# A change to a kernel

A Trainium2 kernel in Tile. Each change is traced through the code before it is run; then its result is given, and at the end why.

## The inputs

From the reference program:

~~~python
D_MODEL = 1024
BATCH = 1
SEQ = 1024
DEPTH = 1
N_HEADS_A = 4
HEAD_QK = 64
HEAD_V = 2 * HEAD_QK
ATTN_WIDTH = N_HEADS_A * HEAD_V
Q_BLOCK = 128
CONV_WIDTH = 512
CONV_KERNEL = 31
Q_COLS = N_HEADS_A * 2 * HEAD_QK
K_COLS = N_HEADS_A * 2 * HEAD_QK
V_COLS = ATTN_WIDTH
GLU_COLS = 2 * CONV_WIDTH
GATE_COLS = 2 * D_MODEL
IN_COLS = Q_COLS + K_COLS + V_COLS + GLU_COLS + GATE_COLS
D_FF = ((8 * D_MODEL + 3 * 256 - 1) // (3 * 256)) * 256
N_BUCKETS = 32
MAX_EXACT = 16
MAX_DISTANCE = 128
EPS = 1e-6
NEG_INF = -1e30
kernel_name = 'hybrid_diffattn_conformer_adaln_block'
_first_inputs = setup_inputs
_narrow_inputs = setup_inputs
~~~

The reference program's inputs, by name, type and shape:

~~~text
x: float32 [1, 1024, 1024]
c: float32 [1, 1024]
w_ada: float32 [1, 1024, 6144]
b_ada: float32 [1, 6144]
norm1_g: float32 [1, 1024]
norm2_g: float32 [1, 1024]
final_g: float32 [1024]
w_in: float32 [1, 1024, 4608]
lambda_q1: float32 [1, 64]
lambda_k1: float32 [1, 64]
lambda_q2: float32 [1, 64]
lambda_k2: float32 [1, 64]
rel_bias: float32 [32, 4]
attn_sub_g: float32 [1, 128]
w_o_attn: float32 [1, 512, 1024]
conv_w: float32 [1, 31, 512]
conv_b: float32 [1, 512]
conv_ln_g: float32 [1, 512]
conv_ln_b: float32 [1, 512]
w_o_conv: float32 [1, 512, 1024]
b_o_conv: float32 [1, 1024]
w_out: float32 [1, 1024, 1024]
w_ffn_in: float32 [1, 1024, 5632]
w_ffn_out: float32 [1, 2816, 1024]
~~~

## The kernel

This version passes the check below. Parts that the changes do not touch are left out, as marked.

~~~python
import math
from contextlib import ExitStack
from functools import partial
import concourse.bass as bass
import concourse.tile as tile
from concourse import mybir
from concourse.masks import make_identity
from concourse._compat import with_exitstack
F32 = mybir.dt.float32
F32R = mybir.dt.float32r
AF = mybir.ActivationFunctionType
ALU = mybir.AluOpType
AX = mybir.AxisListType
P = 128
S = 1024
D = 1024
KD = D // P
KH = KD // 2
# ... lines 19 to 23 left out
NFF = DFF // P
# ... lines 25 to 27 left out
HB = 512
# ... lines 29 to 63 left out
OCH = False
WA = (0, 0, 0, 0, 4, 4, 5, 5, 7)
AO = (0, 0, 1, 0, 0, 0, 2, 0)
AW = ((1, 0, 0, 1, 0, 7, 3, 0), (0, 0, 0, 0, 0, 0, 0, 0))
NWB = 10
# ... lines 69 to 72 left out
GP = 3
# ... lines 74 to 81 left out
O_CB = 72
O_LNG = 76
# ... lines 84 to 89 left out
def tile_hybrid_block(ctx: ExitStack, tc: tile.TileContext, xT, vecs, cvec, lamv, relb, bsel, bmask, jrev,
# ... lines 91 to 110 left out
    V, A, T, G = Engine(nc.vector), Engine(nc.scalar), Engine(nc.tensor), nc.gpsimd
# ... lines 112 to 115 left out
    wp = ctx.enter_context(tc.tile_pool(name="wp", bufs=2))
    tp = ctx.enter_context(tc.tile_pool(name="tp", bufs=4))
    sp = ctx.enter_context(tc.tile_pool(name="sp", bufs=NSLOT))
    dp = ctx.enter_context(tc.tile_pool(name="dp", bufs=1, space=bass.MemoryType.DRAM))
    def slot(name, dt=F32):
        return sp.tile([P, S], dt, tag="s4", name=name)
    def t2(name, dt=F32):
        return tp.tile([P, HB], dt, tag="t2", name=name)
# ... lines 124 to 128 left out
    def hf_sl(hf):
        return slice(hf * HB, (hf + 1) * HB)
    def split_hi(dst, src, scale=1.0):
        return A.activation(dst, src, AF.Copy, scale=scale)
    def split(hi, lo, src):
        split_hi(hi, src)
        V.tensor_tensor(out=lo, in0=src, in1=hi.bitcast(F32), op=ALU.subtract)
    def modulate(hi, lo, tmp, x, rstd, scale, shift):
        V.scalar_tensor_tensor(out=tmp, in0=x, scalar=scale, in1=rstd, op0=ALU.mult, op1=ALU.mult)
        A.activation(hi, tmp, AF.Identity, bias=shift)
        V.scalar_tensor_tensor(out=lo, in0=tmp, scalar=shift, in1=hi.bitcast(F32), op0=ALU.add, op1=ALU.subtract)
    class Weights:
        def __init__(self, src, n, name):
            self.src, self.n, self.name = src, n, name
        def load(self):
            self.raw = wp.tile([P, D], F32, tag="wraw", name=f"wr_{self.name}")
            if len(self.src.shape) == 3:
                k = self.src.shape[0]
                nc.sync.dma_start(self.raw[:, :self.n].rearrange("p (a n) -> p a n", a=k),
                                  self.src.rearrange("a p n -> p a n"))
            else:
                nc.sync.dma_start(self.raw[:, :self.n], self.src)
        def high(self):
            self.hi = wp.tile([P, D], F32R, tag="whi", name=f"wh_{self.name}")
            split_hi(self.hi[:, :self.n], self.raw[:, :self.n])
        def low(self):
            self.lo = wp.tile([P, D], F32R, tag="wlo", name=f"wl_{self.name}")
            V.tensor_tensor(out=self.lo[:, :self.n], in0=self.raw[:, :self.n], in1=self.hi.bitcast(F32)[:, :self.n],
                            op=ALU.subtract)
# ... lines 158 to 175 left out
    def sum_squares(st, m, src, n=KD, dve=False, one=False):
        sq = t2("sq")[:, 0:st.shape[-1]]
        if dve:
            last = V.tensor_tensor(out=sq, in0=src, in1=src, op=ALU.mult)
        else:
            last = A.activation(sq, src, AF.Square)
# ... lines 182 to 190 left out
    def rstd_from(pss, scale, after=None, new=None):
        if after is not None:
            table("natural_log", after)
        rs = []
        for ps in pss:
            r = (new or t2)("rstd")[:, 0:ps.shape[-1]]
            rs.append(r)
            lns = A.activation(r, ps, AF.Ln, bias=eps, scale=scale)
        with tc.issue_after(lns.ins):
            for r in rs:
                A.activation(r, r, AF.Exp, scale=-0.5)
        return rs
    def col(g, k):
        return cols[:, g * KD + k:g * KD + k + 1]
    def ada_sum(g, k, ch, run=lambda f, *a, **kw: f(*a, **kw)):
        i = g * KD + k
        run(V.tensor_tensor_reduce, out=ch, in0=ch, in1=crow, scale=1.0, scalar=bada[:, i:i + 1], op0=ALU.mult,
            op1=ALU.add, accum_out=col(g, k))
# ... lines 209 to 213 left out
    def ada_fetch(pool, tag, bufs=1):
# ... lines 215 to 218 left out
    def ada_step(pool, n=1, fixed=False):
        for _ in range(n):
            if ada_in:
                (g, k), ch, tag = ada_in.pop(0)
                if fixed:
                    with tc.issue_after(V.last.ins):
                        ada_sum(g, k, ch)
                else:
                    ada_sum(g, k, ch)
                if pool is not None:
                    ada_fetch(pool, *tag)
    def conv_steps(p, n):
        cv.append(u[p])
        cw = O_CW + p * CONV
        bias = vec[:, O_CB + p:O_CB + p + 1]
        def tap(s):
            return vec[:, cw + CONV - 1 - s:cw + CONV - s]
        for a in range(S - n, -1, -n):
            src = u[p]
# ... lines 238 to 270 left out
    bsum = small[:, 12:12 + KH]
# ... lines 272 to 279 left out
        V.tensor_scalar(out=bada[:, g * KD:(g + 1) * KD], in0=bada[:, g * KD:(g + 1) * KD], scalar1=1.0, scalar2=None,
                        op0=ALU.add)
# ... lines 282 to 293 left out
        return psG.tile([P, HB], F32, tag="G", name=name)
    with tc.tile_pool(name="psS", bufs=2, space=bass.MemoryType.PSUM) as psS, \
            tc.tile_pool(name="psT", bufs=2, space=bass.MemoryType.PSUM) as psT:
        def bankT(name):
            return psT.tile([P, HB], F32, tag="T", name=name)
        def rms_stat(get, dve=False):
# ... lines 300 to 336 left out
        with tc.tile_pool(name="st", bufs=2) as st:
# ... lines 338 to 362 left out
                    raw = wp.tile([P, D], F32, tag="wraw", name="wqk")
# ... lines 364 to 382 left out
            for j in range(2):
                pe(T.matmul, bcs[j], ones[0:1, :], crow[0:1, hf_sl(j)], start=True, stop=True)
# ... lines 385 to 388 left out
            for k in range(KD):
                sq = t2("sq")
                sqs.append(sq)
                act(A.activation, sq, xs[k], AF.Square)
                if k in KS:
                    j = KS.index(k)
                    act(A.activation, crow[:, hf_sl(j)], bcs[j], AF.Silu)
                if 0 < k < KD - 1:
                    vec_(V.tensor_tensor, out=sqs[0], in0=sqs[0], in1=sq, op=ALU.add)
# ... lines 398 to 404 left out
            act(A.activation, r0, ps, AF.Ln, bias=eps, scale=1.0 / D)
            act(A.activation, r0, r0, AF.Exp, scale=-0.5)
# ... lines 407 to 410 left out
            hs = hf_sl(0)
            def xn(k):
                if k < KD:
                    vec_(V.tensor_tensor, out=xs[k], in0=xs[k], in1=r0, op=ALU.mult)
            def lo0(k):
                vec_(V.tensor_tensor, out=hlo[k][:, hs], in0=xs[k], in1=hhi[k].bitcast(F32)[:, hs], op=ALU.subtract)
# ... lines 417 to 421 left out
            for k in range(KD):
                act(A.activation, xs[k], xs[k], AF.Identity, bias=col(0, k), scale=col(1, k))
# ... lines 424 to 426 left out
                if k % 2 == 0 and k + 2 < KD:
                    wvr.append(wv_load(k + 2))
# ... lines 429 to 445 left out
                vt = [(slice(t * P, (t + 1) * P), vps[t // 2][:, hf_sl(t % 2)]) for t in range(4)]
# ... lines 447 to 453 left out
                for i in range(QS[k - 1] if k else 0, QS[k]):
                    ks = slice(i * P, (i + 1) * P)
                    for j, w in enumerate(wqk):
                        mm3(gps[j], w[0][:, ks], w[1][:, ks], hhi[i][:, 0:HB], hlo[i][:, 0:HB], i == 0, i == KD - 1)
                for i in range(len(xs1), X1[k]):
                    xs1.append(xtile(i, 1))
            vf.extend(slot(f"vf{h}") for h in range(H))
            for t in range(4):
                evac_v(vps[t // 2][:, hf_sl(t % 2)], t)
# ... lines 463 to 468 left out
            for k in range(KD):
                ks = slice(k * P, (k + 1) * P)
                for j, w in enumerate(wqk):
                    mm3(gps[j], w[0][:, ks], w[1][:, ks], hhi[k][:, HB:S], hlo[k][:, HB:S], k == 0, k == KD - 1)
                for t in range(4, 8):
                    tcs = slice(t * P, (t + 1) * P)
                    mm3(vps[t // 2 - 2][:, hf_sl(t % 2)], hhi[k][:, tcs], hlo[k][:, tcs], wvh[k], wvl[k],
# ... lines 476 to 478 left out
            for t in range(4, 8):
                evac_v(vps[t // 2 - 2][:, hf_sl(t % 2)], t)
# ... lines 481 to 486 left out
        for j in range(2):
            V.tensor_tensor(out=lt[:, 2 * j, :], in0=lt[:, 2 * j, :], in1=lt[:, 2 * j + 1, :], op=ALU.mult)
            V.tensor_reduce(out=le[:, j:j + 1], in_=lt[:, 2 * j, :], axis=AX.X, op=ALU.add)
        A.activation(le, le, AF.Exp)
        V.tensor_tensor(out=nlam, in0=le[:, 0:1], in1=le[:, 1:2], op=ALU.subtract)
        V.tensor_scalar(out=nlam, in0=nlam, scalar1=LAM_INIT, scalar2=-1.0, op0=ALU.add, op1=ALU.mult)
        V.tensor_scalar(out=g08, in0=vec[:, O_SUBG:O_SUBG + 1], scalar1=(1.0 - LAM_INIT) * 2.0 ** -32, scalar2=None,
                        op0=ALU.mult)
# ... lines 495 to 502 left out
        V.tensor_tensor(out=bm[:H, 0:384], in0=bps[:H, 0:384], in1=bm[:H, 0:384], op=ALU.add)
# ... lines 504 to 516 left out
        class Proj:
            def __init__(self, col, begin, evac):
                self.begin, self.evac = begin, evac
                self.w = Weights(w_in[col], D, f"in{col}")
            def step(self, s):
# ... lines 522 to 527 left out
                mm3(self.ps, self.w.hi[:, ks], self.w.lo[:, ks], hhi[k][:, hf_sl(hf)], hlo[k][:, hf_sl(hf)],
# ... lines 529 to 531 left out
        def copy_half(ps, t, hf):
            A.activation(t[:, hf_sl(hf)], ps, AF.Copy)
# ... lines 534 to 545 left out
        def lin_proj(p):
            def begin():
                u.append(slot(f"u{p}"))
# ... lines 549 to 555 left out
        def ga_proj(m):
            def begin():
                y.append(slot(f"y{m}"))
# ... lines 559 to 565 left out
        def project(n):
            for _ in range(n):
# ... lines 568 to 570 left out
                if i + 1 < len(work):
                    nxt = work[i + 1].w
                    if s_ == WL[0]:
                        nxt.load()
                    if s_ == WL[1]:
                        nxt.high()
                    if s_ == WL[2]:
                        nxt.low()
                work[i].step(s_)
                pos[:] = (i, s_ + 1) if s_ < 2 * KD - 1 else (i + 1, 0)
        class Softmax:
            def __init__(self, h, i, qk):
                self.h, self.i, self.qk, self.n = h, i, qk, (i + 1) * P
                st = tp.tile([P, 16], F32, tag="mn", name="mn", bufs=4)
                self.mn, self.ls = st[:, 0:4], st[:, 4:6]
# ... lines 586 to 588 left out
            def scores(self, j, ps):
                q, kd, kl = self.qk[0][j], self.qk[1][j], self.qk[2][j]
                qs = slice(self.i * P, (self.i + 1) * P)
                for c0 in range(0, self.n, HB):
                    cs = slice(c0, min(self.n, c0 + HB))
                    T.matmul(ps[:, cs], q[:, qs], kd[:, cs], start=True, stop=False)
                    T.matmul(ps[:, cs], q[:, qs], kl[:, cs], start=False, stop=True)
            def softmax(self, j, ps, e):
                mn, n, w0 = self.mn, self.n, self.w0
                init = mn[:, 2 + j:3 + j] if self.i >= 2 else 3.0e38
                V.tensor_tensor_reduce(out=ps[:, w0:n], in0=ps[:, w0:n], in1=self.bw, scale=1.0, scalar=init,
                                       op0=ALU.add, op1=ALU.min, accum_out=mn[:, j:j + 1])
                A.activation(e[:, :n], ps[:, :n], AF.Exp, bias=mn[:, j:j + 1], scale=-1.0,
                             accum_out=self.ls[:, j:j + 1])
            def run(self, j):
                mn, w0 = self.mn, self.w0
                if self.n > HB:
# ... lines 606 to 610 left out
                    self.es.append(e)
                elif j == 0:
                    pt = psS.tile([P, S], F32, tag="S", name="sc")
                    et = wt.tile([P, S], F32, tag="e", name="e", bufs=4)
                    pss = [pt[:, hf_sl(j)] for j in range(2)]
                    self.es = [et[:, hf_sl(j)] for j in range(2)]
# ... lines 617 to 623 left out
        def weights(es, ls, n):
            V.reciprocal(ls, ls)
            if n >= E2A:
                V.tensor_tensor(out=ls[:, 1:2], in0=ls[:, 1:2], in1=nlam, op=ALU.mult)
                A.activation(es[1][:, :n], es[1][:, :n], AF.Copy, scale=ls[:, 1:2])
            else:
                V.tensor_scalar(out=es[1][:, :n], in0=es[1][:, :n], scalar1=ls[:, 1:2], scalar2=nlam, op0=ALU.mult,
                                op1=ALU.mult)
            V.scalar_tensor_tensor(out=es[0][:, :n], in0=es[0][:, :n], scalar=ls[:, 0:1], in1=es[1][:, :n],
                                   op0=ALU.mult, op1=ALU.add)
            return es[0]
        def turn(jp, t, ws):
            last = t == jp
            wps = bankT("wps")
            for kb in (2 * t, 2 * t + 1):
                for qi in range(2):
# ... lines 640 to 642 left out
                    if last and kb == 2 * jp + 1:
                        c0 = 2 * P
                    T.transpose(wps[:, c0:c0 + P], ws[qi][:, kb * P:(kb + 1) * P], ident)
            n = 3 * P if last else 4 * P
            th, tl = (wt.tile([P, n], F32R, tag=f"wt{n}", name=nm, bufs=2 if last else 6) for nm in ("wth", "wtl"))
# ... lines 648 to 662 left out
        class Norm:
            sc = 2.0 ** (10 - 7 - 64)
            def __init__(self, h, hf):
                self.af = aT[h][:, hf_sl(hf)]
            def square(self):
                self.sq = t2("asq")
                A.activation(self.sq, self.af, AF.Square, scale=2.0 ** -5)
            def rsqrt(self):
# ... lines 671 to 673 left out
                A.activation(self.r, self.ps, AF.Ln, bias=eps64, scale=self.sc)
                A.activation(self.r, self.r, AF.Exp, scale=-0.5)
                self.last = A.activation(self.sq, self.r, AF.Square)
            def newton(self):
                V.scalar_tensor_tensor(out=self.sq, in0=self.ps, scalar=heps, in1=self.sq, op0=ALU.add, op1=ALU.mult)
                A.activation(self.sq, self.sq, AF.Copy, bias=1.5, scale=-0.5 * self.sc)
            def scale(self):
                V.tensor_tensor(out=self.r, in0=self.r, in1=self.sq, op=ALU.mult)
                V.scalar_tensor_tensor(out=self.r, in0=self.ps, scalar=SQ_MAX, in1=self.r, op0=ALU.is_lt, op1=ALU.mult)
                V.scalar_tensor_tensor(out=self.af, in0=self.af, scalar=g08, in1=self.r, op0=ALU.mult, op1=ALU.mult)
        conv_pool.append(wt)
# ... lines 685 to 687 left out
        for h in range(H):
            aT.append(slot(f"a{h}"))
            vh = slot(f"vh{h}", F32R)
            vl = slot(f"vl{h}", F32R)
# ... lines 692 to 702 left out
            def C_(n):
                if n and convs:
                    ntaps[0] += n
                    with tc.issue_after(V.last.ins):
# ... lines 707 to 714 left out
            def T_(jp, *ts):
                for t in ts:
                    tw.setdefault(jp, []).append(turn(jp, t, (wf[2 * jp], wf[2 * jp + 1])))
            def V_(jp):
                av_pair(h, jp, tw[jp], vh, vl)
            def W_(hf):
                split(vh[:, hf_sl(hf)], vl[:, hf_sl(hf)], vf[h][:, hf_sl(hf)])
            def Y_(hf, stage):
                if stage == 0:
                    nm[hf] = Norm(h, hf)
                (nm[hf].square, nm[hf].rsqrt, nm[hf].newton, nm[hf].scale)[stage]()
            def G_(stage):
                if stage == 0:
                    assert pos[0] > 4 * h + 1
                    with tc.issue_after(nm[0].last.ins):
# ... lines 730 to 732 left out
                else:
# ... lines 734 to 736 left out
                    G_.last = V.tensor_tensor(out=u[h], in0=u[h], in1=gts[h], op=ALU.mult)
                    if h < NCA:
                        convs.append(conv_steps(h, HB))
            steps = dict(F=F_, C=C_, S=S_, N=N_, T=T_, V=V_, W=W_, Y=Y_, G=G_)
            for x in PLAN[h].split():
                steps[x[0]](*[int(a) for a in x[1:].split(",")])
            gated = G_.last
# ... lines 744 to 746 left out
    with tc.tile_pool(name="ps2", bufs=6, space=bass.MemoryType.PSUM) as ps2, ExitStack() as fxs:
# ... lines 748 to 751 left out
        def bank(name):
            return ps2.tile([P, HB], F32, tag="B", name=name)
        conv_pool[0] = sx
        convs.extend(conv_steps(p, S) for p in range(NCA, NCV))
        class ConvNorm:
            def means(self):
# ... lines 758 to 760 left out
                for p in range(1, NCV):
                    V.tensor_tensor(out=acc, in0=cv[0] if p == 1 else acc, in1=cv[p], op=ALU.add)
                self.acc = acc
            def center(self):
                for hf in range(2):
                    ps = bankG("mu")
                    T.matmul(ps, ones, self.acc[:, hf_sl(hf)], start=True, stop=True)
                    mu = t2("mu")
                    A.activation(mu, ps, AF.Copy, scale=1.0 / (NCV * P))
                    for p in range(NCV):
                        cf = cv[p][:, hf_sl(hf)]
                        V.tensor_tensor(out=cf, in0=cf, in1=mu, op=ALU.subtract)
            def squares(self):
                self.sqs = []
                for hf in range(2):
                    for p in range(NCV):
                        sq = t2("csq")
                        self.last = A.activation(sq, cv[p][:, hf_sl(hf)], AF.Square)
                        if p:
                            V.tensor_tensor(out=self.sqs[hf], in0=self.sqs[hf], in1=sq, op=ALU.add)
                        else:
                            self.sqs.append(sq)
            def scales(self):
# ... lines 784 to 786 left out
                self.rs = rstd_from(pvs, 1.0 / (NCV * P), self.last)
            def finish(self):
                for p in range(NCV):
                    for hf in range(2):
                        cf = cv[p][:, hf_sl(hf)]
                        V.tensor_tensor(out=cf, in0=cf, in1=self.rs[hf], op=ALU.mult)
                for p in range(NCV):
                    ch, cl = slot(f"cvh{p}", F32R), slot(f"cvl{p}", F32R)
                    cacts.append((ch, cl))
                    A.activation(cv[p], cv[p], AF.Silu, bias=vec[:, O_LNB + p:O_LNB + p + 1],
                                 scale=vec[:, O_LNG + p:O_LNG + p + 1])
# ... lines 798 to 804 left out
        def ga(m, w, low):
            y.append(xslot(f"y{m}"))
            for hf in range(2):
                ps = (bankG if m == NGA else bank)("ga")
                gemm_half(ps, w, hacts, hf)
                A.activation(y[m][:, hf_sl(hf)], ps, AF.Sigmoid)
                advance(convs, CG[hf])
                if hf == 0:
                    low()
                    if m == NGA:
                        split_a(range(AS, H))
        def oa(m0, w, low):
            for i, m in enumerate((m0, m0 + 1)):
                for hf in range(2):
                    ps = bank("oa")
                    gemm_half(ps, [t[:, i * HB:(i + 1) * HB] for t in w], aacts, hf)
                    V.tensor_tensor(out=y[m][:, hf_sl(hf)], in0=ps, in1=y[m][:, hf_sl(hf)], op=ALU.mult)
                    advance(convs, CO[i])
                    if i == 0 and hf == 1:
                        low()
        def gc(m, w, low):
            sgcs.append(slot(f"sgc{m}"))
            for hf in range(2):
                f = stages.get((m, hf))
                if f == cn.finish:
                    low()
                    low = lambda: None
# ... lines 832 to 835 left out
                A.activation(sgcs[m][:, hf_sl(hf)], ps, AF.Sigmoid)
                advance(convs, CG[hf])
                if hf == 0:
                    low()
                ada_step(sx, AG[2 * m + hf], True)
        jobs = [(ga, m, Weights(w_in[GA + m], D, f"ga{m}")) for m in range(NGA, KD)]
        for m in range(0, KD, 2):
            i = [j[1] for j in jobs].index(m + 1) + 1
            jobs.insert(i + OAD if m + 2 < KD else len(jobs), (oa, m, Weights(w_oa[m:m + 2], D, f"oa{m}")))
        jobs.extend((gc, m, Weights(w_in[GA + KD + m], D, f"gc{m}")) for m in range(KD))
# ... lines 846 to 848 left out
        jobs[1][2].load()
        jobs[1][2].high()
        aacts = []
        def split_a(hs):
            for h in hs:
                aacts.append((slot(f"ah{h}", F32R), slot(f"al{h}", F32R)))
                split(*aacts[h], aT[h])
        split_a(range(AS))
        def run(jobs):
            for i, (job, m, w) in enumerate(jobs):
                nxt = jobs[i + 1] if i + 1 < len(jobs) else None
                if nxt and i:
                    nxt[2].load()
                    nxt[2].high()
                low = nxt[2].low if nxt else lambda: None
                if job == oc and m == 0:
                    in_order(OCH, (T, V))
                job(m, (w.hi, w.lo), low)
        yacts = []
        x1 = []
        h2acts = []
        def oc(m0, w, low):
            for i, m in enumerate((m0, m0 + 1)):
                yh = slot(f"yh{m}", F32R)
                yl = slot(f"yl{m}", F32R)
                yacts.append((yh, yl))
                for hf in range(2):
                    hs = hf_sl(hf)
                    sg = sgcs[m][:, hs]
                    ps = bank("oc")
                    gemm_half(ps, [t[:, i * HB:(i + 1) * HB] for t in w], cacts, hf)
                    V.scalar_tensor_tensor(out=sg, in0=ps, scalar=vec[:, O_BOC + m:O_BOC + m + 1],
                                           in1=sg, op0=ALU.add, op1=ALU.mult)
                    V.tensor_tensor(out=sg, in0=y[m][:, hs], in1=sg, op=ALU.add)
                    split(yh[:, hs], yl[:, hs], sg)
                    if i == 0 and hf == 1:
                        low()
                ada_step(sx, AO[m], OCH)
        class Norm2:
            def __init__(self, hf):
                self.hs = hf_sl(hf)
                self.one = hf == 0
            def add(self, m):
                self.sq = t2("sq")
                last = A.activation(self.sq, x1[m][:, self.hs], AF.Square)
                if m == 0:
                    self.acc = self.sq
                elif m < KD - 1 or self.one:
                    V.tensor_tensor(out=self.acc, in0=self.acc, in1=self.sq, op=ALU.add)
                if m == KD - 3:
                    self.last = last
            def stat(self):
                st = bankG("st2")
                T.matmul(st, ones, self.acc, start=True, stop=self.one)
                if not self.one:
                    T.matmul(st, ones, self.sq, start=False, stop=True)
                self.r = rstd_from([st], 1.0 / D, self.last)[0]
            def scale(self, m):
                x = x1[m][:, self.hs]
                V.scalar_tensor_tensor(out=x, in0=x, scalar=col(4, m), in1=self.r, op0=ALU.mult, op1=ALU.mult)
            def shift(self, m):
                x = x1[m][:, self.hs]
                A.activation(x, x, AF.Identity, bias=col(3, m))
            def apply(self, m):
                self.scale(m)
                self.shift(m)
        norms = [Norm2(hf) for hf in range(2)]
        x1_d = dp.tile([KD, P, S], F32, name="x1_d")
        g_d = dp.tile([NFF, P, S], F32, name="g_d")
        gs_d = dp.tile([NST * 7, P, S], F32R, name="gs_d")
        acts = {}
        fx, ada_last = [], []
        def fslot(name, dt=F32):
            return fx[0].tile([P, S], dt, tag="raw", name=name, bufs=2)
        def act_block(name, j, src):
            t = slot(f"{name}_{j}", F32R)
            acts.setdefault(name, []).append(t)
            split(t[:, :HB], t[:, HB:], src)
        def apply0(m):
            norms[0].apply(m)
            act_block("A11" if m < KH else "A12", m % KH, x1[m][:, :HB])
        def wo(i, w, low):
            hf, m = divmod(i, KD)
            hs = hf_sl(hf)
            if i == 0:
                ada_step(None, len(ada_in), OCH)
                sxs.close()
                fx.append(fxs.enter_context(tc.tile_pool(name="fx", bufs=1)))
                for _ in range(2):
                    ada_fetch(fx[0], "raw", 2)
            if hf == 0:
# ... lines 940 to 945 stand in the diff
                norms[0].stat()
            V.scalar_tensor_tensor(out=x1[m][:, hs], in0=ps, scalar=col(2, m), in1=x1[m][:, hs],
# ... lines 948 to 957 stand in the diff
                for n in range(LEAD):
                    prepare(n)
        class Pair:
            PRODUCTS = (("A11", "B11", "X"), ("S1", "T1", "Z"), ("S2", "T2", "X"), ("S4", "B22", "Z"),
                        ("S3", "T3", "X"), ("A12", "B21", "Y"), ("A22", "T4", "X"))
            n = HB
            def __init__(self, i):
                self.i = i
                self.up = i % 2 == 1
                self.f = i // 2 * 2
                self.w, self.banks, self.kept = {}, {}, {}
            def shape(self, ap):
                return ap
            def raw(self, odd):
                if odd:
                    return fx[0].tile([P, D], F32, tag="raw", name="rawu", bufs=2)
                return wp.tile([P, D], F32, tag="wraw", name="rawg")
            def load(self):
                raw = []
                for n in range(2):
                    raw.append(self.raw(self.up))
                    nc.sync.dma_start(raw[n], w_fi[self.f + n + (NFF if self.up else 0)])
                (b11, b21), (b12, b22) = ((t[:, :HB], t[:, HB:]) for t in raw)
                self.b = dict(B11=b11, B21=b21, B12=b12, B22=b22)
            def source(self, name):
                b, n = self.b, self.n
                if name == "T1":
                    self.t = fx[0].tile([P, S], F32, tag="tt", name="tt", bufs=2)
                if name[0] == "T":
                    b[name] = self.shape(self.t[:, n:2 * n] if name == "T3" else self.t[:, :n])
                    x, y = dict(T1=("B12", "B11"), T2=("B22", "T1"), T3=("B22", "B12"), T4=("B21", "T2"))[name]
                    V.tensor_tensor(out=b[name], in0=b[x], in1=b[y], op=ALU.subtract)
                return b[name]
            def prepare(self, p):
                self.low(self.high(p))
            def high(self, p):
                name = self.PRODUCTS[p][1]
                src = self.b[name] if name in self.b else self.source(name)
# ... lines 996 to 1004 stand in the diff
                return acts[name]
            def product(self, p, part=None):
                an, bn, x = self.PRODUCTS[p]
                part = part or range(self.n // P)
                if part[0] == 0:
                    self.first = x not in self.banks
                first = self.first
                if first and part[0] == 0:
                    self.banks[x] = bank("f" + x.lower())
                w = self.w[bn]
                for k in part:
                    a = self.blocks(an)[k]
                    ks = slice(k * P, (k + 1) * P)
                    ls = slice(self.n + k * P, self.n + (k + 1) * P)
                    mm3(self.banks[x], w[:, ks], w[:, ls], a[:, :HB], a[:, HB:], first and k == 0,
                        k == self.n // P - 1, skip_group_check=not first)
            def keep(self, name, x):
                self.kept[name] = t2("kept" + name)
                A.activation(self.kept[name], self.banks[x], AF.Copy)
            def out(self, hf, n, x, kept=None):
                sg = hidden[self.f + n] = hidden.get(self.f + n) or slot(f"g{self.f + n}")
                sg, ps = sg[:, hf_sl(hf)], self.banks[x]
                if not self.up:
                    if kept:
                        V.tensor_tensor(out=sg, in0=ps, in1=self.kept[kept], op=ALU.add)
                    A.activation(sg, sg if kept else ps, AF.Silu)
                    return
                if kept:
                    t = self.kept[kept]
                    V.tensor_tensor(out=t, in0=ps, in1=t, op=ALU.add)
                    ps = t
                V.tensor_tensor(out=sg, in0=ps, in1=sg, op=ALU.mult)
            def evacuate(self, p):
                if p == 0:
                    self.keep("a", "X")
                elif p == 1:
                    self.keep("c", "Z")
                elif p == 2:
                    self.keep("b", "X")
                elif p == 3:
                    self.out(0, 1, "Z", "b")
                elif p == 4:
                    self.out(1, 1, "X", "c")
                    self.store(1)
                elif p == 5:
                    self.out(0, 0, "Y", "a")
                else:
                    self.out(1, 0, "X")
                    self.store(0)
            def store(self, n):
                f = self.f + n
                if self.up and f // 2 not in STR and f < NFF - 2:
                    G.dma_start(g_d[f], hidden[f])
        class Group(Pair):
            n = GP * P
# ... lines 1060 to 1065 left out
            def load(self):
                b = []
                for n in range(2):
                    raw = self.raw(self.up)
                    c0 = 2 * P * STR[0] + self.g * 2 * self.n
                    nc.sync.dma_start(raw[:, :2 * self.n], w_fo[self.m + n][:, c0:c0 + 2 * self.n])
                    t = raw[:, :2 * self.n].rearrange("p (a h n) -> p h a n", h=2, n=P)
                    b.append((t[:, 0], t[:, 1]))
                (b11, b21), (b12, b22) = b
                self.b = dict(B11=b11, B21=b21, B12=b12, B22=b22)
            def blocks(self, name):
                return gacts[self.g][name]
            def evacuate(self, p):
                hf, n, x = self.OUT[p]
                t = x1[self.m + n][:, hf_sl(hf)]
                V.scalar_tensor_tensor(out=t, in0=self.banks[x], scalar=col(5, self.m + n), in1=t, op0=ALU.mult,
                                       op1=ALU.add)
        def g_steps(i):
            a11, a21 = (hidden[2 * i][:, hf_sl(hf)] for hf in range(2))
            a12, a22 = (hidden[2 * i + 1][:, hf_sl(hf)] for hf in range(2))
            def step(name, src, x=None, y=None, op=ALU.subtract):
                def f():
                    t = src
                    if x is not None:
                        t = src if src is not None else t2("gs1")
                        V.tensor_tensor(out=t, in0=x, in1=y, op=op)
                    if name in ("A11", "S1", "S4"):
                        b = slot("gst", F32R)
                    else:
                        b = fx[0].tile([P, D], F32R, tag="wb", name="gstw", bufs=NWB - 4)
                    split_hi(b[:, :HB], t)
                    def rest():
                        V.tensor_tensor(out=b[:, HB:], in0=t, in1=b[:, :HB].bitcast(F32), op=ALU.subtract)
                        G.dma_start(gs_d[(i - STR[0]) * 7 + GB.index(name)], b)
                    return rest
                return f
            return [step("A12", a12), step("A22", a22), step("A11", a11), step("S1", None, a21, a22, ALU.add),
                    step("S3", a21, a11, a21), step("S2", a11, a22, a21), step("S4", a12, a12, a11)]
        hidden = {}
        pairs = [Pair(i) for i in range(NFF)]
        order = [(pairs[j], p) for p in (0, 5, 1, 2, 3, 4, 6) for j in range(2)]
        order += [(g, p) for g in pairs[2:] for p in range(7)]
        nblock, nfx = [0], [NWB - 4]
        def weight_block():
            n = nblock[0] % (nfx[0] + 4)
            nblock[0] += 1
            if n < nfx[0]:
                return fx[0].tile([P, D], F32R, tag="wb", name="wb", bufs=NWB - 4)
            return wp.tile([P, D], F32R, tag="whi" if n % 2 else "wlo", name="wbp")
# ... lines 1115 to 1124 stand in the diff
                    if 0 <= i - k < KH:
# ... lines 1126 to 1144 stand in the diff
            split_hi(t[:, :HB], src)
# ... lines 1146 to 1163 stand in the diff
        in_order(True, (T, V, A))
        for m in range(WA[KD], KD):
            apply0(m)
        two = pairs[:2]
        V.tensor_tensor(out=bsum, in0=cols[:, 3 * KD:3 * KD + KH], in1=cols[:, 3 * KD + KH:4 * KD], op=ALU.add)
        def products(p):
            for k in range(KH):
                for g in two:
                    g.product(p, (k,))
        def evacuations(p):
# ... lines 1174 to 1210 stand in the diff
        evacuations(6)
        prepare(16)
        nprep = 17
        gacts = {}
        x1 = []
        ORDER = [a for a, b, x in Pair.PRODUCTS]
        wanted = [(g, name, k) for g in range(NST // GP) for name in ORDER for k in range(GP)]
        def fetch_blocks(group, n):
            while n and wanted and wanted[0][0] == group:
                n -= 1
                g, name, k = wanted.pop(0)
                if GP * ORDER.index(name) + k in ((2, 3), (3, 4), (5, 6))[g]:
                    t = fx[0].tile([P, D], F32R, tag="wb", name="gbw", bufs=NWB - 4)
                else:
                    t = slot("gb", F32R)
                nc.gpsimd.dma_start(t, gs_d[(g * GP + k) * 7 + GB.index(name)])
                gacts.setdefault(g, {}).setdefault(name, []).append(t)
        def x1r():
            x1.append(slot(f"x1r{len(x1)}"))
            with tc.issue_after(T.last.ins):
                nc.sync.dma_start(x1[-1], x1_d[len(x1) - 1])
        seq = pairs + [Group(i) for i in range(NST // GP * KD // 2)]
        order += [(g, p) for g in seq[NFF:] for p in range(7)]
        late = []
        for n, (g, p) in enumerate(order):
            if n < 14:
                continue
            i = n // 7
            first = i < NFF
            if p == (1 if first else 3) and i + 2 < len(seq):
                seq[i + 2].load()
            g.product(p)
            if first and g.up and p == 4 and g.i // 2 in STR:
                late = g_steps(g.i // 2)
            lows = []
            for _ in range(2):
                if nprep < len(order) and nprep <= n + (LEAD if n < 16 else LEAD - 1 if nprep < 7 * NFF else LEAD2):
                    nfx[0] = NWB - 6 if nprep < 7 * NFF else 2
                    h = order[nprep][0]
                    lows.append(partial(h.low, h.high(order[nprep][1])))
                    nprep += 1
            if late:
                lows.append(late.pop(0)())
            g.evacuate(p)
            for f in lows:
                f()
            if first:
                if not g.up and p == 5 and ada_todo and g.i >= 4:
                    (c, k), ch = ada_todo.pop(0), slot("ada2")
                    nc.sync.dma_start(ch, w_ada[c, k])
                    ada_last.append((c, k, ch))
                if g.up and p == 2 and ada_last:
                    ada_sum(*ada_last.pop(0))
# ... lines 1264 to 1272 stand in the diff
                if i == NFF + 1 and p < 2:
                    with tc.issue_after(T.last.ins):
                        G.dma_start(g_d[NFF - 2 + p], hidden[NFF - 2 + p])
                if g.m == 2 and p == 0:
                    fetch_blocks(g.g + 1, 7)
                elif g.m == KD - 2:
                    fetch_blocks(g.g + 1, GP)
        in_order(False, (T, V, A))
        def fetch(f):
            raw = slot(f"gl{f}", F32R)
            nc.sync.dma_start(raw.bitcast(F32), g_d[f])
            return raw
        def g_split(f, raw):
            hi = slot(f"gh{f}", F32R)
            split(hi, raw, raw.bitcast(F32))
            return hi, raw
        grp = [f for f in range(NFF) if f // 2 not in STR]
        n = len(grp)
        raws = [fetch(f) for f in grp]
        g_acts = [g_split(f, raw) for f, raw in zip(grp, raws)]
        wl = []
        for q in range(0, KD, S // (n * P)):
            nm = S // (n * P)
            lo = slot("fol", F32R)
            hi = slot("foh", F32R)
            raw = wp.tile([P, D], F32, tag="wraw", name="for")
# ... lines 1299 to 1302 left out
            for i in range(nm):
                wl.append((hi[:, i * n * P:(i + 1) * n * P], lo[:, i * n * P:(i + 1) * n * P]))
        parts = (slice(0, HB), slice(HB, HB + HB // 2), slice(HB + HB // 2, S))
# ... lines 1306 to 1310 left out
        def end(hs, engine):
            sums = rest if hs == parts[-1] else [accs[hs]]
            for i, t in enumerate(sums):
                T.matmul(stf[hs], ones, t, start=(i == 0 and not rest), stop=(i == len(sums) - 1))
            r = rstd_from([stf[hs]], 1.0 / D, lasts[hs], fslot if hs != parts[-1] else None)[0]
            for m in range(KD):
                t = x1[m][:, hs]
                if weighted(hs, m):
                    engine.tensor_tensor(out=t, in0=t, in1=r, op=ALU.mult)
                else:
                    V.scalar_tensor_tensor(out=t, in0=t, scalar=fg(m), in1=r, op0=ALU.mult, op1=ALU.mult)
                (nc.scalar if m % 2 and hs == parts[-1] else nc.sync).dma_start(outT[m][:, hs], t)
        for i, hs in enumerate(parts):
            nt = hs.stop - hs.start
            stf[hs] = bankG("stf")[:, 0:nt]
            one = hs != parts[-1]
            for m in range(KD):
                ps = bank("fo")[:, 0:nt]
                for k, (ah, al) in enumerate(g_acts):
                    ks = slice(k * P, (k + 1) * P)
                    mm3(ps, wl[m][0][:, ks], wl[m][1][:, ks], ah[:, hs], al[:, hs], k == 0, k == n - 1)
                    if not one and m == KD - 1 and k == 1:
                        T.matmul(stf[hs], ones, accs[hs], start=True, stop=False)
                if i and m == EP:
                    end(parts[i - 1], G)
                t = x1[m][:, hs]
                V.scalar_tensor_tensor(out=t, in0=ps, scalar=col(5, m), in1=t, op0=ALU.mult, op1=ALU.add)
                final = KD - 1 if one else KD - NL - 1
                sq = t2("sq")[:, 0:nt] if m else bank("acc")[:, 0:nt]
                if one or m < KD - 1:
                    sqi = A.activation(sq, t, AF.Square)
                else:
                    V.tensor_tensor(out=sq, in0=t, in1=t, op=ALU.mult)
                if m == 0:
                    accs[hs] = sq
                elif one or m < KD - NL:
                    acc = sq if m == final else accs[hs]
                    V.tensor_tensor(out=acc, in0=accs[hs], in1=sq, op=ALU.add)
                    accs[hs] = acc
                else:
                    rest.append(sq)
                if m == (KD - 3 if one else KD - 2):
                    lasts[hs] = sqi
                if weighted(hs, m):
                    A.activation(t, t, AF.Copy, scale=fg(m))
# ... lines 1356 to 1371 left out
def kernel(x, c, w_ada, b_ada, norm1_g, norm2_g, final_g, w_in, lambda_q1, lambda_k1, lambda_q2, lambda_k2,
# ... lines 1373 to 1393 left out
    wada = np.ascontiguousarray(np.transpose(w_ada[0])).reshape(6, KD, P, D)
    wv = np.ascontiguousarray(w_in[0][:, 1024:1536]).reshape(KD, P, HB)
# ... lines 1396 to 1404 left out
    for n, a in named:
        arrays[f"in_{n}"] = a
        args.append(nc.dram_tensor(f"in_{n}", a.shape, mybir.dt.from_np(a.dtype), kind="ExternalInput").ap())
# ... lines 1408 to 1412 left out
    return np.ascontiguousarray(np.transpose(oT.reshape(D, S))).reshape(1, S, D)
~~~

## The check

Each version is built for the chip and then run in the instruction-level simulator with its race detector on. The run must end, and the outputs must be finite and agree with the reference within bounds. A version can fail by a data race, a semaphore race, a deadlock, NaN or inf, wrong values, a read of memory that it has not written, or a refusal by the build. The simulator fills memory that was never written with NaN and refuses most reads of bytes that still belong to an earlier tile. Tile gives a tile its slot at its first write; tiles of one tag take their slots in the order in which the code first writes them, while other ready work may be reordered; a deadlock over slots is found when the kernel is built.

## Change 1, to the kernel above

~~~diff
--- before.py
+++ after.py
@@ -940,6 +940,8 @@
                 x1.append(slot(f"x1_{m}"))
                 nc.sync.dma_start(x1[m], xT[m])
             low()
+            if i:
+                ada_step(fx[0], AW[(i - 1) // KD][(i - 1) % KD], OCH)
             ps = bank("wo")
             gemm_half(ps, w, yacts, hf)
             if i == KD + WS:
@@ -948,10 +950,12 @@
                                    op0=ALU.mult, op1=ALU.add)
             G.dma_start(x1_d[m][:, hs], x1[m][:, hs])
             norms[hf].add(m)
-            ada_step(fx[0], AW[hf][m], OCH)
             if hf:
                 for j in range(WA[m], WA[m + 1]):
                     apply0(j)
+            if i == 2 * KD - 1:
+                for j in range(KH - 2):
+                    weigh22(j)
             if i == 2 * KD - 2:
                 pairs[0].load()
                 pairs[1].load()
@@ -996,9 +1000,13 @@
                 w = self.w[name] = weight_block()
                 split_hi(self.shape(w[:, :self.n]), src)
                 return w, src
-            def low(self, part):
+            def low(self, part, dma=False):
                 w, src = part
                 n = self.n
+                if dma:
+                    A.activation(w[:, n:2 * n], w[:, :n].bitcast(F32), AF.Copy, scale=-1.0)
+                    G.dma_start(w[:, n:2 * n], src, accum_op=ALU.add)
+                    return
                 V.tensor_tensor(out=self.shape(w[:, n:2 * n]), in0=src, in1=self.shape(w[:, :n].bitcast(F32)),
                                 op=ALU.subtract)
             def blocks(self, name):
@@ -1115,10 +1123,10 @@
         def prepare(n):
             if n < len(order):
                 order[n][0].prepare(order[n][1])
-        def both(*ns):
+        def both(*ns, dma=False):
             parts = [(order[n][0], order[n][0].high(order[n][1])) for n in ns]
             for g, part in parts:
-                g.low(part)
+                g.low(part, dma)
         def staged(*stages):
             for i in range(KH + len(stages) - 1):
                 for k, f in enumerate(stages):
@@ -1126,19 +1134,46 @@
                         f(i - k)
         def new_block(name):
             acts[name] = [None] * KH
-        sums1 = {}
+        wide, sums1, a22s = [], [], []
+        def weigh22(j):
+            a22s.append(x1[KH + j][:, HB:])
+            A.activation(a22s[j], a22s[j], AF.Copy, scale=col(4, KH + j))
+        def weigh1(j):
+            if j % 2 == 0:
+                wide.append(slot(f"s1_{j}"))
+            sums1.append(wide[-1][:, hf_sl(j % 2)])
+            V.scalar_tensor_tensor(out=sums1[j], in0=x1[j][:, HB:], scalar=col(4, j), in1=a22s[j], op0=ALU.mult,
+                                   op1=ALU.add)
         def scale1(j):
-            for m in (j, KH + j):
-                norms[1].scale(m)
+            if j >= KH - 2:
+                weigh1(j)
+            t = sums1[j]
+            V.tensor_tensor(out=t, in0=t, in1=norms[1].r, op=ALU.mult)
             acts["S1"][j] = slot(f"S1_{j}", F32R)
-            t = sums1[j] = two[j % 2].t[:, HB:]
-            V.tensor_tensor(out=t, in0=x1[j][:, HB:], in1=x1[KH + j][:, HB:], op=ALU.add)
             A.activation(acts["S1"][j][:, :HB], t, AF.Identity, bias=bsum[:, j:j + 1])
-            for m in (j, KH + j):
-                norms[1].shift(m)
         def low1(j):
             t = acts["S1"][j]
             V.scalar_tensor_tensor(out=t[:, HB:], in0=sums1[j], scalar=bsum[:, j:j + 1],
+                                   in1=t[:, :HB].bitcast(F32), op0=ALU.add, op1=ALU.subtract)
+        def sum2(j):
+            t = sums1[j]
+            V.scalar_tensor_tensor(out=t, in0=t, scalar=bsum[:, j:j + 1], in1=x1[j][:, :HB], op0=ALU.add,
+                                   op1=ALU.subtract)
+            high("S2", j, t)
+        def sum3(j):
+            norms[1].scale(j)
+            a21 = x1[j][:, HB:]
+            V.scalar_tensor_tensor(out=a21, in0=x1[j][:, :HB], scalar=col(3, j), in1=a21, op0=ALU.subtract,
+                                   op1=ALU.subtract)
+            high("S3", j, a21)
+        def sum22(j):
+            t = a22s[j]
+            V.tensor_tensor(out=t, in0=t, in1=norms[1].r, op=ALU.mult)
+            acts["A22"][j] = slot(f"A22_{j}", F32R)
+            A.activation(acts["A22"][j][:, :HB], t, AF.Identity, bias=col(3, KH + j))
+        def low22(j):
+            t = acts["A22"][j]
+            V.scalar_tensor_tensor(out=t[:, HB:], in0=a22s[j], scalar=col(3, KH + j),
                                    in1=t[:, :HB].bitcast(F32), op0=ALU.add, op1=ALU.subtract)
         def high(name, j, src):
             t = acts[name][j] = slot(f"{name}_{j}", F32R)
@@ -1146,18 +1181,10 @@
         def low(name, j, src):
             t = acts[name][j]
             V.tensor_tensor(out=t[:, HB:], in0=src, in1=t[:, :HB].bitcast(F32), op=ALU.subtract)
-        def sums(j):
-            a11, a21, a22 = x1[j][:, :HB], x1[j][:, HB:], x1[KH + j][:, HB:]
-            V.tensor_tensor(out=a21, in0=a11, in1=a21, op=ALU.subtract)
-            V.tensor_tensor(out=a11, in0=a22, in1=a21, op=ALU.subtract)
-            high("S2", j, a11)
         def sum4(j):
             a12 = x1[KH + j][:, :HB]
-            V.tensor_tensor(out=a12, in0=a12, in1=x1[j][:, :HB], op=ALU.subtract)
+            V.tensor_tensor(out=a12, in0=a12, in1=sums1[j], op=ALU.subtract)
             high("S4", j, a12)
-        def blocks(name, get):
-            new_block(name)
-            staged(lambda j: high(name, j, get(j)), lambda j: low(name, j, get(j)))
         jobs += [(oc, m, Weights(w_oc[m:m + 2], D, f"oc{m}")) for m in range(0, KD, 2)]
         jobs.extend((wo, i, Weights(w_out[i % KD], D, f"wo{i}")) for i in range(2 * KD))
         run(jobs)
@@ -1174,37 +1201,44 @@
             for g in two:
                 g.evacuate(p)
         both(6, 7, 8, 9)
+        for j in range(KH - 2):
+            weigh1(j)
+        for t in ("T3", "T4"):
+            for g in two:
+                g.source(t)
+        pairs[2].load()
+        pairs[3].load()
         two[0].product(0)
         norms[1].stat()
+        for j in range(KH - 2, KH):
+            weigh22(j)
         two[1].product(0)
-        evacuations(0)
         new_block("S1")
         for g in two:
             g.product(5)
         staged(scale1, low1)
+        both(10, 11, dma=True)
+        evacuations(0)
         products(1)
         new_block("S2")
-        staged(sums, lambda j: low("S2", j, x1[j][:, :HB]))
+        staged(sum2, lambda j: low("S2", j, sums1[j]))
         evacuations(5)
         evacuations(1)
         products(2)
         new_block("S4")
         staged(sum4, lambda j: low("S4", j, x1[KH + j][:, :HB]))
+        both(12, 13, dma=True)
         evacuations(2)
         products(3)
-        for t in ("T3", "T4"):
-            for g in two:
-                g.source(t)
-        pairs[2].load()
-        pairs[3].load()
-        both(10, 11)
-        blocks("S3", lambda j: x1[j][:, HB:])
+        new_block("S3")
+        staged(sum3, lambda j: low("S3", j, x1[j][:, HB:]))
         evacuations(3)
         for g in two:
             g.product(4)
-        both(12, 13)
-        blocks("A22", lambda j: x1[KH + j][:, HB:])
-        evacuations(4)
+        two[0].evacuate(4)
+        new_block("A22")
+        staged(sum22, low22)
+        two[1].evacuate(4)
         for g in two:
             g.product(6)
         both(14, 15)
@@ -1264,9 +1298,10 @@
                 if i == NFF - 2 and p == 5:
                     fetch_blocks(0, 4)
                 if i == NFF - 1:
-                    fetch_blocks(0, GP)
-                    if p >= 5:
+                    if p == 0:
                         x1r()
+                        x1r()
+                    fetch_blocks(0, GP if p else 1)
             else:
                 if p in (3, 5) and len(x1) < KD:
                     x1r()
~~~

### Trace

1. The diff, hunk by hunk.
   - `wo`: the background `ada_step` moves from the end of trip i-1 to after `low()` of trip i, with index `AW[(i - 1) // KD][(i - 1) % KD]`.
   - `wo`, i = 15: `weigh22(0)` and `weigh22(1)` scale the second halves of x1[4] and x1[5] in place.
   - `Pair.low`: new `dma` branch, an ACT copy of -hi and a GpSimd accumulating DMA of `src`. `both` passes the flag.
   - The helpers `scale1`, `sums` and `blocks` are replaced by `weigh22`, `weigh1`, `scale1`, `sum2`, `sum3`, `sum22` and `low22`. New "s4" tiles `s1_0` and `s1_2` appear, and `norms[1].r` gains later readers.
   - Main sequence: T3/T4 sources and the loads of pairs 2 and 3 move up, `evacuations(0)` moves down, `both(10..13)` use DMA, and `evacuations(4)` is divided.
   - Tail: the two `x1r()` calls move from p = 5, 6 to p = 0, with `fetch_blocks(0, GP if p else 1)`.

2. Moved `ada_step`. At i = 1 the count is AW[0][0] = 1; at i = 6 it is AW[0][5] = 7; at i = 7 it is 3; at i = 8 it is AW[0][7] = 0. The unused final entry AW[1][7] is 0, so no step is lost. Each sum still precedes the `V.scalar_tensor_tensor` of the same trip, and the first `apply0` comes at i = 11 (WA[3] = 0, WA[4] = 4). This closes.

3. Are the new names bound before use? `wide, sums1, a22s = [], [], []` and `weigh22` stand above `run(jobs)`, so i = 15 finds them. a22s is filled 0, 1 in `wo` and 2, 3 after `norms[1].stat()`. weigh1 runs 0, 1 before the stat and 2, 3 inside `scale1`. `wide[-1]` is s1_0 for j = 0, 1 and s1_2 for j = 2, 3. Bound and in range.

4. Does `weigh22` damage a needed value? `norms[hf].add(m)` and `G.dma_start(x1_d[m]...)` read x1[4] and x1[5] at i = 12 and 13, before the in-place scale in the code, and Tile orders write after read. For x1[6] and x1[7] the scale follows the last add. No harm here.

5. The algebra.
   - S1: (x·c4 + a22·c4)·r + bsum, the old scaled sum plus both shifts.
   - S2: sums1 + bsum - A11. The old form, a22 - (a11 - a21), is equal to it.
   - S4: A12 - sums1, and `sum2` has left S2 in sums1.
   - S3: `norms[1].scale(j)`, then (A11 - c3) - a21, which is A11 - A21. A11 is no longer overwritten before this.
   - A22: a22s·r + col(3, KH + j).
   All five agree with the old forms.

6. The early T sources. `order` indices are 0,1 → p0; 2,3 → p5; 4,5 → p1; 6,7 → p2; 8,9 → p3; 10,11 → p4; 12,13 → p6. T4 overwrites T2 in `self.t[:, :n]`, but T2's high and low were made by `both(6, 7, 8, 9)`. T3 occupies `self.t[:, n:2 * n]`, and sums1 no longer lives there. After T3/T4 nothing reads the raw tiles of pairs 0 and 1, so the loads of pairs 2 and 3 may reuse those slots. Closed by `b[name] = self.shape(...)`.

7. The DMA low. Destination `w[:, n:2 * n]` is F32R and `src` is F32 in SBUF. The Trainium skill's DMA page says cast and per-element accumulate belong to the GpSimd queue, and this DMA is issued there. Its rule that an accumulate must wait for other accesses to the same bytes is met, because the ACT write of -hi is an earlier access of the same tile. Where the rounding falls when cast and accumulate combine, the Trainium skill does not say. That is a residual doubt about values and decides nothing yet.

8. "s4" slots. NSLOT is left out. In `wo`, 8 x1 + 16 yacts + 7 A blocks = 31 are live together. After `run`, all the new sequence's tiles without any release are 8 + 8 + 2 + 4·4 + 2 hidden = 36, and the releases of A11, A12 and S1 take off 12. The additional two therefore stay below the earlier peak of 31.

9. The "t2" tag. `tp` has `bufs=4`, and `t2` gives no other count, so four slots serve the tag. `norms[1].r` comes from `rstd_from([st], 1.0 / D, self.last)[0]` with `new` absent, so it is a "t2" tile. `keep` also takes `t2("kept" + name)`. Who holds a slot when?
   - After `stat`: r. The squares and acc are dead.
   - `evacuations(0)`: a0, a1. Live: r, a0, a1 = 3.
   - `evacuations(5)`: `out(0, 0, "Y", "a")` reads a0 and a1 for the last time. Live: r.
   - `evacuations(1)`: c0, c1, needed until p4. Live: r, c0, c1 = 3.
   - `evacuations(2)`: b0 takes the fourth slot. b1 needs a fifth.

10. Is r still held there? Formerly its last readers were the `norms[1].scale(m)` calls in `scale1`, before S2, so c0, c1, b0, b1 filled exactly four. Now `sum3` calls `norms[1].scale(j)` and `sum22` has `in1=norms[1].r`; both stand after `evacuations(2)`. So r cannot be released earlier, and c0 and c1 wait for p4.

11. Can b0 free a slot for b1 instead? b0 is read last by `two[0].evacuate(3)`, `V.tensor_tensor(out=sg, in0=ps, in1=self.kept[kept], ...)`. On V this stands after `staged(sum3, lambda j: low("S3", ...))`. `low("S3", 0)` reads the hi written by `split_hi`, an ACT instruction that stands after keep b1 on A. `in_order(True, (T, V, A))` was called before this part, and `in_order(False, ...)` comes only after the loop over `order`. Its body is left out; its name and arguments say the three engines keep code order.

12. The cycle then: A's keep b1 waits for a t2 slot; the nearest release is V's evacuation of b0; V must first pass low S3; low S3 waits for A's high S3; that is behind keep b1. The other holders are no nearer: c0 is freed by `two[0].evacuate(4)`, which needs S3 products, and r is freed after `sum22`. Releases that never come make a deadlock over slots.

13. A check on step 9: could a0 or a1 still be counted, or b0 be absent? `evacuate(2)` runs for both pairs, `for g in two: g.evacuate(p)`, each with its own `kept`. The count of five stands.

14. Tail. Group 0 wants 7·3 = 21 blocks; calls give 4 + 1 + 6·3 = 23, and `while n and wanted and wanted[0][0] == group` stops the excess. Two `x1r` calls still occur. The slot margin there cannot be totalled.

15. Weighing. The value doubt of step 7 is only possible. The five live "t2" tiles in four slots, with A and V held in code order, block the schedule at build. The forecast is a deadlock found when the kernel is built; the remaining uncertainty is the unseen body of `in_order`.

Verdict before the run: it deadlocks (chance of passing: 10 in 100).

### Result

The version deadlocked.

~~~text
DeadlockException: Deadlock detected!
Tile rawg_5951 (needed by I-5952, InstDMACopy from kernel.py::983) is waiting for a slot of tag 'wraw' of pool 'wp' (bufs=2); all of that tag's slots are held by rawg_5593, rawg_5595.
Tile rawu_6086 (needed by I-6087, InstDMACopy from kernel.py::983) is waiting for a slot of tag 'raw' of pool 'fx' (bufs=2); all of that tag's slots are held by rawu_5597, rawu_5599.
Tile keptb_5794 (needed by I-5795, InstActivation from kernel.py::101) is waiting for a slot of tag 't2' of pool 'tp' (bufs=4); all of that tag's slots are held by keptb_5792, keptc_5740, keptc_5742, rstd_5618.
If the tiles on a line above must be live at the same time, raise bufs= for their tag or give some of them another tag.
  line 1444, in kernel: with tile.TileContext(nc) as tc:
~~~

## Trying a fix

Steps 9 to 12 found this: rstd_5618 is r, keptc_5740 and keptc_5742 are c0 and c1, keptb_5792 is b0, and keptb_5794 is b1, the fifth tile for four "t2" slots. The wraw and raw lines are later loads behind it. One kept tile can leave the tag.

~~~diff
--- before.py
+++ after.py
@@ -1028,5 +1028,8 @@
                         k == self.n // P - 1, skip_group_check=not first)
             def keep(self, name, x):
-                self.kept[name] = t2("kept" + name)
+                if self.i == 0 and name == "c":
+                    self.kept[name] = hidden[0][:, HB:]
+                else:
+                    self.kept[name] = t2("kept" + name)
                 A.activation(self.kept[name], self.banks[x], AF.Copy)
             def out(self, hf, n, x, kept=None):
~~~

`evacuations(5)` creates hidden[0] and fills its first half; its second half stays idle until `evacuate(6)`. c0 fits there, and `two[0].evacuate(4)` reads it before that overwrite. Live "t2" tiles become r, c1, b0 and b1, four in four slots, with no new "s4" tile. The remaining risks are the accumulating DMA into F32R and the earlier `x1r()` pair, whose slot margin rests on left-out numbers. Passing is somewhat more likely than not. Chance of passing: 66 in 100.

The patched version passed the check.

The run confirms that with c0 in hidden[0] the build finds a schedule and the simulated outputs agree with the reference; the patched version was not run on a chip. The patch cures the fault, adding no slot and undoing no line of the change. It gives up uniformity: `self.i == 0` relies on `evacuations(5)` standing before `evacuations(1)`. Raising `bufs=4` of `tp` is another place, if SBUF has room.

## Why change 1 failed

The rule comes from the code's counts and order: a tag's tiles that are live together must fit its `bufs`, unless a release can come without passing the blocked write.

Before the change, the last readers of r were the `norms[1].scale(m)` calls in `scale1`, coded before the first `keep("b", "X")`. Its slot was free again in time, and c0, c1, b0 and b1 filled the four exactly.

On a chip. The build stops while the instructions are being ordered, so no program exists and nothing reaches a chip.

The trace in hindsight. The forecast before the run was right, and by the real cause; steps 9 to 12 decided it.

Step 8 is false in its total: "8 + 8 + 2 + 4·4 + 2 hidden = 36" counts four block families, but S1, S2, S4, S3 and A22 are five of KH = 4 each, so the total is 40. Its "7 A blocks = 31 are live together" is too high by two in code order: `apply0(5)` and `apply0(6)` stand after the `gemm_half` of i = 15, the last read of `yacts`, so 8 + 16 + 5 = 29 are live there. 40 less the 12 released is 28, still under 29, so its conclusion survives.

Step 8 also lacks NSLOT, and steps 11 and 12 rest on the left-out body of `in_order`; the deadlock fits that reading. The value doubt of step 7 and the slot doubt of step 14 are settled for this check: the patched version keeps the accumulating DMA and the early `x1r()` calls, and it passed.

To carry over. When a change moves the last read of a tile later, recount every tile of its tag live up to that read against `bufs`, then follow the nearest release through the engines' code order to see whether it waits on the blocked write.
